# VectorE schedule of the gated feed-forward stage: order of work during the down projection, and the point at which PSUM banks 4 to 7 are handed over

A Trainium2 kernel in raw Bass, reviewed for correctness before it was run.

## The reference

~~~python
import math
import jax, jax.numpy as jnp
from jax import lax
import numpy as np
D_MODEL = 1024
BATCH = 1
SEQ = 512
DEPTH = 1
HEAD_DIM = 64
D_MIX = D_MODEL
D_ATTN = D_MIX // 2
D_SGU = D_MIX - D_ATTN
N_ATTN_HEADS = D_ATTN // HEAD_DIM
N_SGU_GROUPS = D_SGU // HEAD_DIM
SGU_GROUP_DIM = D_SGU // N_SGU_GROUPS
D_IN_PROJ = 3 * D_ATTN + 2 * D_SGU
DILATED_BRANCHES = ((128, 1), (512, 4), (2048, 16))
SGU_CHUNK = 128
D_FF = 4 * D_MODEL
N_REL_BUCKETS = 32
REL_MAX_DISTANCE = 1024
RMS_EPS = 1e-6
LN_EPS = 1e-5
NEG_INF = -1e30
def rms_norm(x, g):
    xf = x.astype(jnp.float32)
    y = xf * lax.rsqrt(jnp.mean(xf * xf, axis=-1, keepdims=True) + RMS_EPS)
    return (y * g.astype(jnp.float32)).astype(x.dtype)
def layer_norm(x, g, b):
    xf = x.astype(jnp.float32)
    mu = jnp.mean(xf, axis=-1, keepdims=True)
    xc = xf - mu
    y = xc * lax.rsqrt(jnp.mean(xc * xc, axis=-1, keepdims=True) + LN_EPS)
    return (y * g.astype(jnp.float32) + b.astype(jnp.float32)).astype(x.dtype)
def t5_bucket(rel):
    half = N_REL_BUCKETS // 2
    max_exact = half // 2
    ret = jnp.where(rel > 0, half, 0)
    n = jnp.abs(rel)
    nf = jnp.maximum(n, 1).astype(jnp.float32)
    large = max_exact + (jnp.log(nf / max_exact) / math.log(REL_MAX_DISTANCE / max_exact)
                         * (half - max_exact)).astype(jnp.int32)
    large = jnp.minimum(large, half - 1)
    return ret + jnp.where(n < max_exact, n, large)
def dilated_window_branch(q, k, v, rel_bias, window, dil):
    B, S, H, Dh = q.shape
    half = window // (2 * dil)
    blk = half
    L = S // dil
    nb = -(-L // blk)
    Lp = nb * blk
    def to_blocks(t):
        t = t.reshape(B, L, dil, H, Dh).transpose(0, 2, 1, 3, 4)
        t = jnp.pad(t, ((0, 0), (0, 0), (0, Lp - L), (0, 0), (0, 0)))
        return t.reshape(B, dil, nb, blk, H, Dh)
    def neighbourhood(t):
        tp = jnp.pad(t, ((0, 0), (0, 0), (1, 1), (0, 0), (0, 0), (0, 0)))
        return jnp.concatenate([tp[:, :, :-2], tp[:, :, 1:-1], tp[:, :, 2:]], axis=3)
    qb = to_blocks(q)
    kw = neighbourhood(to_blocks(k))
    vw = neighbourhood(to_blocks(v))
    q_local = jnp.arange(blk)
    k_local = jnp.arange(3 * blk) - blk
    rel = k_local[None, :] - q_local[:, None]
    bias = rel_bias[t5_bucket(rel * dil)].astype(jnp.float32)
    k_idx = jnp.arange(nb)[:, None] * blk + k_local[None, :]
    valid = (jnp.abs(rel) <= half)[None] & ((k_idx >= 0) & (k_idx < L))[:, None, :]
    s = jnp.einsum('brnqhd,brnkhd->brnhqk', qb, kw).astype(jnp.float32)
    s = s + bias.transpose(2, 0, 1)
    s = jnp.where(valid[:, None], s, NEG_INF)
    m = jnp.max(s, axis=-1, keepdims=True)
    p = jnp.exp(s - m)
    den = jnp.sum(p, axis=-1, keepdims=True)
    o = jnp.einsum('brnhqk,brnkhd->brnqhd', (p / den).astype(v.dtype), vw)
    lse = (m + jnp.log(den))[..., 0].transpose(0, 1, 2, 4, 3)
    o = o.reshape(B, dil, Lp, H, Dh)[:, :, :L].transpose(0, 2, 1, 3, 4).reshape(B, S, H, Dh)
    lse = lse.reshape(B, dil, Lp, H)[:, :, :L].transpose(0, 2, 1, 3).reshape(B, S, H)
    return o, lse
def dilated_attention(q, k, v, rel_bias):
    outs, lses = [], []
    for window, dil in DILATED_BRANCHES:
        o, l = dilated_window_branch(q, k, v, rel_bias, window, dil)
        outs.append(o)
        lses.append(l)
    w = jax.nn.softmax(jnp.stack(lses, axis=0), axis=0)
    return jnp.einsum('ibsh,ibshd->bshd', w.astype(q.dtype), jnp.stack(outs, axis=0))
def spatial_gating(u, v, ln_g, ln_b, w_s, b_s):
    B, S, _ = u.shape
    nc = S // SGU_CHUNK
    v = layer_norm(v, ln_g, ln_b).reshape(B, nc, SGU_CHUNK, N_SGU_GROUPS, SGU_GROUP_DIM)
    mixed = jnp.einsum('gts,bnsgc->bntgc', w_s, v) + b_s.T[None, None, :, :, None]
    return u * mixed.reshape(B, S, D_SGU)
def hybrid_layer(x, g_pre_mix, w_in, sgu_ln_g, sgu_ln_b, sgu_w, sgu_b, w_out, g_post_mix,
                 g_pre_ffn, w_ff1, w_ff2, g_post_ffn, rel_bias):
    B, S, _ = x.shape
    h = rms_norm(x, g_pre_mix)
    z = h @ w_in
    q, k, v, zu, zv = jnp.split(
        z, [D_ATTN, 2 * D_ATTN, 3 * D_ATTN, 3 * D_ATTN + D_SGU], axis=-1)
    q = q.reshape(B, S, N_ATTN_HEADS, HEAD_DIM) * (HEAD_DIM ** -0.5)
    k = k.reshape(B, S, N_ATTN_HEADS, HEAD_DIM)
    v = v.reshape(B, S, N_ATTN_HEADS, HEAD_DIM)
    attn = dilated_attention(q, k, v, rel_bias).reshape(B, S, D_ATTN)
    sgu = spatial_gating(jax.nn.gelu(zu), jax.nn.gelu(zv), sgu_ln_g, sgu_ln_b, sgu_w, sgu_b)
    mix = jnp.concatenate([attn, sgu], axis=-1) @ w_out
    x = x + rms_norm(mix, g_post_mix)
    h = rms_norm(x, g_pre_ffn)
    f = jnp.square(jax.nn.relu(h @ w_ff1)) @ w_ff2
    return x + rms_norm(f, g_post_ffn)
def first_inputs(seed: int = 0) -> dict:
    key = jax.random.key(seed)
    ks = jax.random.split(key, 16)
    f32 = jnp.float32
    def nrm(k, shape, scale):
        return jax.random.normal(k, shape, f32) * scale
    def gain(k, shape):
        return 1.0 + 0.05 * jax.random.normal(k, shape, f32)
    return {
        "x": jax.random.normal(ks[0], (BATCH, SEQ, D_MODEL), f32),
        "g_pre_mix": gain(ks[1], (DEPTH, D_MODEL)),
        "w_in": nrm(ks[2], (DEPTH, D_MODEL, D_IN_PROJ), D_MODEL ** -0.5),
        "sgu_ln_g": gain(ks[3], (DEPTH, D_SGU)),
        "sgu_ln_b": nrm(ks[4], (DEPTH, D_SGU), 0.02),
        "sgu_w": nrm(ks[5], (DEPTH, N_SGU_GROUPS, SGU_CHUNK, SGU_CHUNK), SGU_CHUNK ** -0.5),
        "sgu_b": gain(ks[6], (DEPTH, N_SGU_GROUPS, SGU_CHUNK)),
        "w_out": nrm(ks[7], (DEPTH, D_MIX, D_MODEL), D_MIX ** -0.5),
        "g_post_mix": gain(ks[8], (DEPTH, D_MODEL)),
        "g_pre_ffn": gain(ks[9], (DEPTH, D_MODEL)),
        "w_ff1": nrm(ks[10], (DEPTH, D_MODEL, D_FF), D_MODEL ** -0.5),
        "w_ff2": nrm(ks[11], (DEPTH, D_FF, D_MODEL), D_FF ** -0.5),
        "g_post_ffn": gain(ks[12], (DEPTH, D_MODEL)),
        "rel_bias": nrm(ks[13], (N_REL_BUCKETS, N_ATTN_HEADS), 0.5),
    }
def first_block(x, g_pre_mix, w_in, sgu_ln_g, sgu_ln_b, sgu_w, sgu_b, w_out, g_post_mix,
              g_pre_ffn, w_ff1, w_ff2, g_post_ffn, rel_bias):
    for layer in range(DEPTH):
        x = hybrid_layer(x, g_pre_mix[layer], w_in[layer], sgu_ln_g[layer], sgu_ln_b[layer],
                         sgu_w[layer], sgu_b[layer], w_out[layer], g_post_mix[layer],
                         g_pre_ffn[layer], w_ff1[layer], w_ff2[layer], g_post_ffn[layer],
                         rel_bias)
    return x
DEPTH_2 = 2
CHUNK = 64
EPS = 1e-6
D_CONV = D_MODEL // 2
N_CONV_GROUPS = 4
CONV_WIDTH = 31
D_POOL = D_MODEL // 2
POOL_WINDOWS = (2, 4, 8, 16)
N_POOL_GROUPS = len(POOL_WINDOWS)
POOL_GROUP = D_POOL // N_POOL_GROUPS
HG_HEADS = 8
HG_DK = D_MODEL // HG_HEADS
HG_DV = HG_DK
D_HG = HG_HEADS * HG_DK
D_FF_2 = -(-8 * D_MODEL // (3 * 256)) * 256
N_EVEN = (DEPTH_2 + 1) // 2
N_ODD = DEPTH_2 // 2
def rmsnorm(x, g):
    xf = x.astype(jnp.float32)
    y = xf * lax.rsqrt(jnp.mean(xf * xf, axis=-1, keepdims=True) + EPS)
    return (y * g.astype(jnp.float32)).astype(x.dtype)
def layernorm(x, g, b):
    xf = x.astype(jnp.float32)
    mu = jnp.mean(xf, axis=-1, keepdims=True)
    var = jnp.mean(jnp.square(xf - mu), axis=-1, keepdims=True)
    y = (xf - mu) * lax.rsqrt(var + EPS)
    return (y * g.astype(jnp.float32) + b.astype(jnp.float32)).astype(x.dtype)
def swiglu_ffn(h, w1, w3, w2):
    return (jax.nn.silu(h @ w1) * (h @ w3)) @ w2
def conv_pool_mixer(h, w_in, dw_w, dw_b, ln_g, ln_b, pool_w, pool_scale, w_out):
    B, T, _ = h.shape
    z = h @ w_in
    a_val = z[..., :D_CONV]
    a_gate = z[..., D_CONV:2 * D_CONV]
    u = z[..., 2 * D_CONV:]
    a = a_val * jax.nn.sigmoid(a_gate)
    a = lax.conv_general_dilated(
        a, dw_w[:, None, :].astype(a.dtype), window_strides=(1,),
        padding=[(CONV_WIDTH - 1, 0)],
        dimension_numbers=('NWC', 'WIO', 'NWC'),
        feature_group_count=D_CONV) + dw_b
    a = jax.nn.silu(layernorm(a, ln_g, ln_b))
    ug = u.reshape(B, T, N_POOL_GROUPS, POOL_GROUP)
    cs = jnp.cumsum(ug.astype(jnp.float32), axis=1)
    cs = jnp.pad(cs, ((0, 0), (1, 0), (0, 0), (0, 0)))
    t = jnp.arange(T)
    means = []
    for g, w in enumerate(POOL_WINDOWS):
        lo = jnp.maximum(t + 1 - w, 0)
        s = cs[:, 1:, g] - cs[:, lo, g]
        cnt = jnp.minimum(t + 1, w).astype(jnp.float32)[:, None]
        means.append(s / cnt)
    pooled = jnp.stack(means, axis=2)
    d = (pooled - ug.astype(jnp.float32)).astype(u.dtype)
    p = jnp.einsum('btgc,gcd->btgd', d, pool_w).reshape(B, T, D_POOL) * pool_scale
    return jnp.concatenate([a, p], axis=-1) @ w_out
def hgrn2_mixer(h, w_in, lb, gn_g, w_out):
    B, T, _ = h.shape
    NC = T // CHUNK
    z = h @ w_in
    q, f_raw, i, g = jnp.split(z, 4, axis=-1)
    f = lb + (1.0 - lb) * jax.nn.sigmoid(f_raw.astype(jnp.float32))
    log_f = jnp.log(f)
    k = 1.0 - f
    def to_chunks(a, dh):
        a = a.astype(jnp.float32).reshape(B, NC, CHUNK, HG_HEADS, dh)
        return a.transpose(1, 0, 3, 2, 4)
    qc = to_chunks(q, HG_DK)
    kc = to_chunks(k, HG_DK)
    vc = to_chunks(i, HG_DV)
    bc = jnp.cumsum(to_chunks(log_f, HG_DK), axis=3)
    tril = jnp.tril(jnp.ones((CHUNK, CHUNK), dtype=bool))
    def step(S, inp):
        qt, kt, vt, bt = inp
        diff = bt[:, :, :, None, :] - bt[:, :, None, :, :]
        decay = jnp.exp(jnp.where(tril[:, :, None], diff, -jnp.inf))
        scores = jnp.einsum('bhtk,bhsk,bhtsk->bhts', qt, kt, decay)
        o = (jnp.einsum('bhts,bhsv->bhtv', scores, vt)
             + jnp.einsum('bhtk,bhkv->bhtv', qt * jnp.exp(bt), S))
        b_last = bt[:, :, -1:, :]
        S = (jnp.exp(b_last[:, :, 0, :])[..., None] * S
             + jnp.einsum('bhsk,bhsv->bhkv', kt * jnp.exp(b_last - bt), vt))
        return S, o
    S0 = jnp.zeros((B, HG_HEADS, HG_DK, HG_DV), jnp.float32)
    _, o = lax.scan(step, S0, (qc, kc, vc, bc))
    o = o.transpose(1, 0, 3, 2, 4).reshape(B, T, HG_HEADS, HG_DV)
    o = o * lax.rsqrt(jnp.mean(o * o, axis=-1, keepdims=True) + EPS)
    o = o * gn_g.astype(jnp.float32).reshape(HG_HEADS, HG_DV)
    o = o.reshape(B, T, D_HG).astype(h.dtype) * jax.nn.silu(g)
    return o @ w_out
def second_inputs(seed: int = 0) -> dict:
    key = jax.random.key(seed)
    ks = jax.random.split(key, 20)
    nrm = lambda k, shape, s: jax.random.normal(k, shape, jnp.float32) * s
    gain = lambda k, shape: 1.0 + 0.05 * jax.random.normal(k, shape, jnp.float32)
    d_in0 = 2 * D_CONV + D_POOL
    return {
        "x": jax.random.normal(ks[0], (BATCH, SEQ, D_MODEL), jnp.float32),
        "norm_mix_g": gain(ks[1], (DEPTH_2, D_MODEL)),
        "norm_ffn_g": gain(ks[2], (DEPTH_2, D_MODEL)),
        "final_g": gain(ks[3], (D_MODEL,)),
        "cp_w_in": nrm(ks[4], (N_EVEN, D_MODEL, d_in0), D_MODEL ** -0.5),
        "cp_dw_w": nrm(ks[5], (N_EVEN, CONV_WIDTH, D_CONV), CONV_WIDTH ** -0.5),
        "cp_dw_b": nrm(ks[6], (N_EVEN, D_CONV), 0.01),
        "cp_ln_g": gain(ks[7], (N_EVEN, D_CONV)),
        "cp_ln_b": nrm(ks[8], (N_EVEN, D_CONV), 0.01),
        "cp_pool_w": nrm(ks[9], (N_EVEN, N_POOL_GROUPS, POOL_GROUP, POOL_GROUP), POOL_GROUP ** -0.5),
        "cp_pool_scale": gain(ks[10], (N_EVEN, D_POOL)),
        "cp_w_out": nrm(ks[11], (N_EVEN, D_CONV + D_POOL, D_MODEL), (D_CONV + D_POOL) ** -0.5),
        "hg_w_in": nrm(ks[12], (N_ODD, D_MODEL, 4 * D_HG), D_MODEL ** -0.5),
        "hg_lb_logits": nrm(ks[13], (DEPTH_2, D_HG), 0.1),
        "hg_gn_g": gain(ks[14], (N_ODD, D_HG)),
        "hg_w_out": nrm(ks[15], (N_ODD, D_HG, D_MODEL), D_HG ** -0.5),
        "ffn_w1": nrm(ks[16], (DEPTH_2, D_MODEL, D_FF_2), D_MODEL ** -0.5),
        "ffn_w3": nrm(ks[17], (DEPTH_2, D_MODEL, D_FF_2), D_MODEL ** -0.5),
        "ffn_w2": nrm(ks[18], (DEPTH_2, D_FF_2, D_MODEL), D_FF_2 ** -0.5),
    }
def second_block(x, norm_mix_g, norm_ffn_g, final_g, cp_w_in, cp_dw_w, cp_dw_b,
              cp_ln_g, cp_ln_b, cp_pool_w, cp_pool_scale, cp_w_out, hg_w_in,
              hg_lb_logits, hg_gn_g, hg_w_out, ffn_w1, ffn_w3, ffn_w2):
    p = jax.nn.softmax(hg_lb_logits.astype(jnp.float32), axis=0)
    lower_bounds = jnp.cumsum(p, axis=0) - p[0:1]
    h = x
    for layer in range(DEPTH_2):
        hn = rmsnorm(h, norm_mix_g[layer])
        j = layer // 2
        if layer % 2 == 0:
            mix = conv_pool_mixer(hn, cp_w_in[j], cp_dw_w[j], cp_dw_b[j], cp_ln_g[j],
                                  cp_ln_b[j], cp_pool_w[j], cp_pool_scale[j], cp_w_out[j])
        else:
            mix = hgrn2_mixer(hn, hg_w_in[j], lower_bounds[layer], hg_gn_g[j], hg_w_out[j])
        h = h + mix
        h = h + swiglu_ffn(rmsnorm(h, norm_ffn_g[layer]), ffn_w1[layer], ffn_w3[layer], ffn_w2[layer])
    return rmsnorm(h, final_g)
def setup_inputs(seed=0):
    out = dict(first_inputs(seed))
    for name, value in second_inputs(seed + 1).items():
        if name != "x":
            out[name + "_2"] = value
    return out
def reference(
    x, g_pre_mix, w_in, sgu_ln_g, sgu_ln_b, sgu_w, sgu_b, w_out, g_post_mix, g_pre_ffn, w_ff1,
    w_ff2, g_post_ffn, rel_bias, norm_mix_g_2, norm_ffn_g_2, final_g_2, cp_w_in_2, cp_dw_w_2,
    cp_dw_b_2, cp_ln_g_2, cp_ln_b_2, cp_pool_w_2, cp_pool_scale_2, cp_w_out_2, hg_w_in_2,
    hg_lb_logits_2, hg_gn_g_2, hg_w_out_2, ffn_w1_2, ffn_w3_2, ffn_w2_2,
):
    x = first_block(
        x, g_pre_mix, w_in, sgu_ln_g, sgu_ln_b, sgu_w, sgu_b, w_out, g_post_mix, g_pre_ffn,
        w_ff1, w_ff2, g_post_ffn, rel_bias,
    )
    return second_block(
        x, norm_mix_g_2, norm_ffn_g_2, final_g_2, cp_w_in_2, cp_dw_w_2, cp_dw_b_2, cp_ln_g_2,
        cp_ln_b_2, cp_pool_w_2, cp_pool_scale_2, cp_w_out_2, hg_w_in_2, hg_lb_logits_2,
        hg_gn_g_2, hg_w_out_2, ffn_w1_2, ffn_w3_2, ffn_w2_2,
    )
_drawn_inputs = setup_inputs
def setup_inputs(seed=0):
    import zlib
    import numpy as np
    out = dict(_drawn_inputs(seed))
    spreads = {}
    factors = {'sgu_ln_b': 4.551,
     'cp_dw_b_2': 8.0,
     'cp_ln_g_2': 3.489,
     'cp_ln_b_2': 8.0,
     'cp_pool_scale_2': 2.801,
     'hg_gn_g_2': 3.664}
    for name, (base, spread) in spreads.items():
        noise = np.random.default_rng([zlib.crc32(name.encode()), seed]).standard_normal(out[name].shape)
        drawn = base * np.exp(spread * noise) if base else spread * noise
        out[name] = __import__('jax').numpy.asarray(drawn.astype(out[name].dtype))
    for name, factor in factors.items():
        out[name] = (out[name] * factor).astype(out[name].dtype)
    return out
~~~

## The kernel before

This version passed the check below.

Parts that the change does not touch are left out, as marked.

~~~python
import math
from contextlib import ExitStack
import numpy as np
import concourse.bass as bass
from concourse import mybir
ALU = mybir.AluOpType
ACT = mybir.ActivationFunctionType
F32 = mybir.dt.float32
F32R = mybir.dt.float32r
I32 = mybir.dt.int32
P = 128
SEQ = 512
D = 1024
KT = D // P
TT = SEQ // P
HEAD_DIM = 64
D_ATTN = D // 2
PAIRS = D_ATTN // P
N_HEADS = D_ATTN // HEAD_DIM
SGU_TILES = (D - D_ATTN) // P
D_FF = 4 * D
D_FF_2 = -(-8 * D // (3 * 256)) * 256
TAPS = 31
PAD = TAPS - 1
PHASES = 4
GROUP = P // PHASES
SHIFTS = -(-(TAPS + PHASES - 1) // PHASES)
LAG = SHIFTS - 1
POOL_WINDOWS = (2, 4, 8, 16)
POOL_PAD = 16
HG_HEADS = D // P
WIN = 128
LEVELS = [1, 2, 4, 8, 16, 32, 64]
HGOUT_ORDER = ((0, 0), (0, 2), (0, 4), (1, 0), (1, 2), (1, 4), (0, 6), (1, 6))
CPOUT_ORDER = ((0, 4), (0, 6), (1, 4), (1, 6), (0, 0), (0, 2), (1, 0), (1, 2))
OUT_ORDER = ((0, 0), (1, 0), (2, 0), (0, 1), (1, 1), (2, 1), (3, 0), (3, 1))
N_BUCKETS = 32
REL_MAX = 1024
BRANCHES = ((128, 1), (512, 4), (2048, 16))
SKEW = SEQ + SEQ - P
COPIES = 16
LOG_TABLES = "natural_log_exp_and_others"
EXP_TABLES = "exp_and_others"
GELU_CUBE = 0.044715
GELU_SCALE = math.sqrt(2.0 / math.pi)
RING = 4
COLS = 512
AHEAD = 2
FFN_GROUPS = D_FF // COLS
GLU_GROUPS = D_FF_2 // 256
U_ZV = 0
U_QKV = U_ZV + 4
U_WOUT = U_QKV + 4 * PAIRS
U_FFN = U_WOUT + 8
U_CPIN = U_FFN + 8 * FFN_GROUPS
U_CPOUT = U_CPIN + 12
U_GLU = [U_CPOUT + 8, 0]
U_HGIN = U_GLU[0] + 6 * GLU_GROUPS
U_HGOUT = U_HGIN + 4 * HG_HEADS
U_GLU[1] = U_HGOUT + 8
UNITS = U_GLU[1] + 6 * GLU_GROUPS
FORMS = 7
TAGS = ("y1", "u2", "u3", "p5", "c11", "c12", "c21")
SUM_OF = {1: 2, 2: 3, 3: 1, 5: 4}
HALF = SEQ // 2
SLOTS = 12
BLOCKS = 2 * (GLU_GROUPS - 2)
PAIRS_IN_LOOP = 3
LATER_UNITS = 8 + 2 * BLOCKS + 4 * (PAIRS_IN_LOOP + 1)
N_LOOP, N_TURN = 2 * FORMS + 1, 4 * FORMS + 8
SLOTS_USED = N_LOOP + PAIRS_IN_LOOP * N_TURN + 5 * FORMS
DOWN_SLOTS = 8 * (PAIRS_IN_LOOP + 1)
TAIL = 1 + 4 * PAIRS_IN_LOOP
# ... lines 74 to 79 left out
def block_slot(j):
    if j == 0:
        return 0
    if j == TAIL + 4:
        return block_slot(j - 1) + FORMS
    return N_LOOP + N_TURN * ((j - 1) // 4) + FORMS * ((j - 1) % 4)
def form_slot(layer, n):
    order = list(range(8, SLOTS))
# ... lines 88 to 98 left out
VECTORS = (("g_pre_mix", 8), ("g_post_mix", 8), ("g_pre_ffn", 8), ("g_post_ffn", 8),
# ... lines 100 to 102 left out
COL = {}
for _name, _n in VECTORS:
    COL[_name] = sum(n for _, n in VECTORS[:len(COL)])
N_VEC = sum(n for _, n in VECTORS)
LINE = 32
# ... lines 108 to 176 left out
def build(nc, x, w, vec, sgu_w, sgu_b, rel_bias, dw_w, pool_w, ident_c, onehot_c, lnmult_c,
# ... lines 178 to 180 left out
    with ExitStack() as ctx:
        def sb(name, shape, dt=F32, scope=ctx):
            return scope.enter_context(nc.sbuf_tensor(name, shape, dt))
        def sem(name):
            return ctx.enter_context(nc.semaphore(name))
# ... lines 186 to 321 left out
        ps = ctx.enter_context(nc.psum_tensor("ps", [P, 8, 512], F32))
# ... lines 323 to 406 left out
        tokens_hi = sem("tokens_hi")
        tokens_lo = sem("tokens_lo")
        sums_ready = sem("sums_ready")
        form_hi = sem("form_hi")
# ... lines 411 to 516 left out
        def _(sp):
# ... lines 518 to 602 left out
            def glu(layer):
# ... lines 604 to 622 left out
                def after_block(j, half, i=None):
                    n = BLOCKS * layer + j
                    if half:
                        sp.wait_ge(form_lo, at(i, 4 * FORMS, FORMS * n + FORMS))
                    else:
                        sp.wait_ge(sums_ready, at(i, 16, 4 * n + 3))
# ... lines 629 to 692 left out
        def _(pool):
# ... lines 694 to 755 left out
            def glu_lo(layer):
                first = U_GLU[layer]
                def down_low(i):
                    for d in range(8):
                        n = N_LOOP + 4 * FORMS + d
                        s = form_slot(layer, n)
                        u = first + 22 + d // 2
# ... lines 763 to 768 left out
                with pool.Fori(0, PAIRS_IN_LOOP) as i:
                    down_low(i)
                pool.sem_inc(unit_lo, LATER_UNITS - 8)
                for j in range(6):
                    lo_part(first + LATER_UNITS + j)
# ... lines 774 to 792 left out
        def _(act):
# ... lines 794 to 1132 left out
            def glu(layer):
# ... lines 1134 to 1145 left out
                def slot_free(n, i):
                    if n < 4:
                        act.wait_ge(tokens_lo, FORMS * layer + 4)
                    elif n < SLOTS:
                        act.wait_ge(unit_begun, first + 6 + (n - 4) // 2)
# ... lines 1151 to 1222 left out
                def during_down(gate_before, y, i=None):
                    silu_tile(gate_before, i)
                    for f in range(FORMS):
                        high(y, f, i)
                def last_unit(j):
# ... lines 1228 to 1254 left out
                split(first, 5)
                for f in range(FORMS):
                    high(0, f)
                for d in range(3):
                    down_high(FORMS, d)
                up_silu(1, 0)
                token_hi(4)
# ... lines 1262 to 1267 left out
                for d in range(3, 6):
                    down_high(FORMS, d)
                silu_first(0)
                down_high(FORMS, 6)
                silu_second(0)
                down_high(FORMS, 7)
                during_down(0, 1)
                with act.Fori(0, PAIRS_IN_LOOP) as i:
                    during_up(1, 2, None, i)
                    during_gate(2, 3, 1, i)
                    during_up(3, 4, 2, i)
                    ahead_of_down(4, N_LOOP + 4 * FORMS, 3, i)
                    during_down(4, 5, i)
                during_up(TAIL, TAIL + 1)
                during_gate(TAIL + 1, TAIL + 2, TAIL)
                during_up(TAIL + 2, TAIL + 3, TAIL + 1)
                during_gate(TAIL + 3, TAIL + 4, TAIL + 2)
                act.sem_inc(unit_hi, LATER_UNITS - 8)
                last_unit(0)
                silu_tile(TAIL + 3)
# ... lines 1288 to 1324 left out
            def core(n, units, before_it, following=None):
                L = len(LEVELS)
# ... lines 1327 to 1400 left out
        def _(pe):
# ... lines 1402 to 1750 left out
            def glu(layer, n):
                first, stage = U_GLU[layer], f"glu{layer}"
                downs = [[("d", h, m) for m in range(4)] for h in range(2)]
                def products(j, slots_before, i=None):
                    for f in range(FORMS):
                        s = form_slot(layer, block_slot(j) + f)
                        b = part_bank(layer, j, TAGS[f])
                        x_hi, x_lo = rounded_tokens(f)
                        pe.wait_ge(form_lo, at(i, 4 * FORMS, FORMS * (BLOCKS * layer + j) + f + 1))
                        if j == 0:
                            pe.wait_ge(tokens_lo, FORMS * layer + f + 1)
                        pe.wait_ge(drained[b], part_nth(layer, j, i, TAGS[f]) - 1)
                        for k in range(4):
# ... lines 1764 to 1802 left out
                products(0, 0)
                down_pair(FORMS, 0, 0, lambda kt: pe.wait_ge(ghid_lo, 4 * layer + kt + 1))
                with pe.Fori(0, PAIRS_IN_LOOP) as i:
                    products(1, 2, i)
                    for j in range(2, 5):
                        products(j, 1, i)
                    down_pair(N_LOOP + 4 * FORMS, 8, i + 1, parts_made(0, i), i)
                products(TAIL, 2)
                for j in range(TAIL + 1, TAIL + 5):
                    products(j, 1)
                pe.sem_inc(unit_begun, LATER_UNITS - 8 - 1)
                made = parts_made(4 * PAIRS_IN_LOOP)
                for q in range(4):
# ... lines 1816 to 1835 left out
            def core(n, dense, before_it, between=((4, 6), (6, 9), (9, 12), (12, 15), (15, 17), (17, 19), (19, 21), (21, 23),
                                                   (23, 26), (26, 32))):
                L = len(LEVELS)
# ... lines 1839 to 1939 left out
        def _(dve):
# ... lines 1941 to 1976 left out
            def post_normed(i, rs_n, gain, name):
                dve.wait_ge(rs_half, i + 1)
                dve.sem_inc(sq_used, i + 1)
                dve.scalar_tensor_tensor(out=acc[:, 0, first_cols], in0=acc[:, 0, first_cols], scalar=col(gain, 0),
                                         in1=rs[:, first_cols], op0=ALU.mult, op1=ALU.mult).then_inc(post_half, 1)
# ... lines 1982 to 2020 left out
            def rel_rows():
# ... lines 2022 to 2025 left out
                dve.wait_ge(rel_made, 2)
                dve.sem_inc(drained[7], 1)
            def scaled(k):
                b = banks.bank("start", ("tmp", k % 2))
# ... lines 2030 to 2052 left out
            dve.wait_ge(h32_ready, KT)
            dve.sem_inc(drained[4], 1)
            dve.wait_ge(h32_lo, KT)
            for b in (5, 6):
                dve.sem_inc(filled[b], 1)
                dve.sem_inc(drained[b], 1)
            dve.wait_ge(filled[5], nth("small", "taps"))
            dve.tensor_copy(taps[:, 0:TAPS, :], bank("small", "taps")[:, 0:4 * TAPS].rearrange("p (t j) -> p t j", j=4))\
# ... lines 2061 to 2077 left out
            dve.wait_ge(sgu_step, 4)
            dve.sem_inc(drained[4], 1)
            sum_tiles(gsum[:, :], sgu_vt, lambda m: dve.wait_ge(sgu_sq, m + 1), gsum_step, 3)
            for e in range(2):
# ... lines 2082 to 2085 left out
            dve.wait_ge(sgu_step, 8)
            dve.sem_inc(drained[7], 1)
            def qk_low(e, p):
                own, other = own_rows(e), own_rows(1 - e)
# ... lines 2090 to 2096 left out
                if e:
                    dve.wait_ge(qk_lo, p * 4 + 4)
                    dve.sem_inc(drained[0], 1)
                    dve.sem_inc(drained[1], 1)
            qk_low(0, 0)
            for j in range(2):
# ... lines 2103 to 2314 left out
            def taps_released(d):
                dve.wait_ge(tap_done[d], (TAPS + 1) // 2 + 1)
                for b in (banks.bank("cpin", ("even", d)), banks.bank("cpin", ("odd", d))):
                    dve.sem_inc(filled[b], 1)
                    dve.sem_inc(drained[b], 1)
            gate_in(0, 1)
            value_in(0, 1)
# ... lines 2322 to 2349 left out
            dve.wait_ge(cln_step, 4)
            dve.sem_inc(drained[b], 1)
            sum_tiles(csum[:, :], csq, lambda j: dve.wait_ge(cln_sq, j + 1), csum_step, 3)
            dve.wait_ge(crs_ready, 1)
# ... lines 2354 to 2366 left out
            def glu(layer, finish):
# ... lines 2368 to 2378 left out
                                             scalar=col("norm_ffn_g_2", KT * layer + k), in1=spread,
                                             op0=ALU.mult, op1=ALU.mult).then_inc(tokens_made, 1)
                def token_one():
                    token_step(n1[:, :, HALF:], n1[:, :, HALF:], n1[:, :, 0:HALF], ALU.subtract, 9)
                def token_two():
                    token_step(t2[:, :, :], n2[:, :, HALF:], n1[:, :, HALF:], ALU.subtract, 10)
                def last_token_sum():
                    token_step(t4, n2[:, :, 0:HALF], t2[:, :, :], ALU.subtract, 11)
                def token_lo(f):
                    hi, lo = rounded_tokens(f)
                    dve.wait_ge(tokens_hi, FORMS * layer + f + 1)
                    if f == 4:
                        dve.wait_ge(tokens_hi, FORMS * layer + 6)
                    if f == 6:
                        dve.wait_ge(tokens_made, 12 * layer + 12)
                    dve.tensor_tensor(lo, token_source(f), hi.bitcast(F32), ALU.subtract).then_inc(tokens_lo, 1)
                def up_drain(g, i):
                    dve.wait_ge(filled[i], nth(stage, ("m", i), g))
                    dve.tensor_tensor(gate[:, i, :], ps[:, i, :], rs[:, :], ALU.mult).then_inc(drained[i], 1)
                    dve.wait_ge(filled[2 + i], nth(stage, ("m", 2 + i), g))
                    dve.tensor_tensor(ghid[:, i, :], ps[:, 2 + i, :], rs[:, :], ALU.mult).then_inc(drained[2 + i], 1)
                def up_hidden(g):
                    for i in range(2):
                        dve.wait_ge(drained[2 + i], nth(stage, ("m", 2 + i), g))
                        dve.wait_ge(silu_ready, 4 * layer + 2 * g + i + 1)
                        dve.tensor_tensor(ghid[:, i, :], silu[:, i, :], ghid[:, i, :], ALU.mult).then_inc(ghid_ready, 1)
                def up_lo(g):
                    for i in range(2):
                        dve.wait_ge(ghid_ready, 4 * layer + 2 * g + i + 1)
                        dve.wait_ge(ghid_hi, 4 * layer + 2 * g + i + 1)
                        dve.tensor_tensor(m_lo[:, 2 * g + i, :], ghid[:, i, :], m_hi[:, 2 * g + i, :].bitcast(F32),
                                          ALU.subtract).then_inc(ghid_lo, 1)
                def weight_sum(j, k, i=None):
                    a11, a21, a12, a22 = raw_parts(layer, j)
                    s1, s2, s3, s4 = (in_tiles(wsums[:, n, :]) for n in range(4))
                    out, in0, in1, op = {1: (s1, a21, a22, ALU.add), 2: (s2, s1, a11, ALU.subtract),
                                         3: (s3, a11, a21, ALU.subtract), 4: (s4, a12, s2, ALU.subtract)}[k]
                    if k == 1:
                        for half in range(2):
                            u = first + block_unit(j) + half
                            dve.wait_ge(unit_in[u % RING], at(i, 96, 32 * (u // RING + 1)))
                    if k in (2, 4):
                        dve.wait_ge(sums_ready, at(i, 16, 4 * (BLOCKS * layer + j) + k // 2))
                    dve.tensor_tensor(out, in0, in1, op).then_inc(sums_ready, 1)
                def low(j, f, i=None):
                    n = block_slot(j) + f
                    s = form_slot(layer, n)
                    dve.wait_ge(form_hi, at(i, N_TURN, SLOTS_USED * layer + n + 1))
                    if f in SUM_OF:
                        dve.wait_ge(sums_ready, at(i, 16, 4 * (BLOCKS * layer + j) + SUM_OF[f]))
                    dve.tensor_tensor(in_tiles(lo_slot(s)), form_source(layer, j, f), in_tiles(hi_slot(s)).bitcast(F32),
                                      ALU.subtract).then_inc(form_lo, 1)
                def first_down_low(d):
                    n = FORMS + d
                    s = form_slot(layer, n)
                    u = first + 10 + d // 2
                    dve.wait_ge(form_hi, SLOTS_USED * layer + n + 1)
                    dve.tensor_tensor(lo_slot(s), raw[:, u % RING, d % 2, :], hi_slot(s).bitcast(F32), ALU.subtract)\
                        .then_inc(down_lo, 1)
                def group_of(j):
                    return (GLU_GROUPS - 2) * layer + j // 2
                def filled_part(j, tag, i):
                    dve.wait_ge(filled[part_bank(layer, j, tag)], part_nth(layer, j, i, tag))
                def drained_part(j, tag, i):
                    dve.wait_ge(drained[part_bank(layer, j, tag)], part_nth(layer, j, i, tag))
                def add_u2(j, i=None):
                    filled_part(j, "u2", i)
                    drained_part(j, "y1", i)
                    dve.tensor_tensor(u2[:, :], part(layer, j, "u2"), y1[:, :], ALU.add)\
                        .then_inc(drained[part_bank(layer, j, "u2")], 1)
                def add_u3(j, i=None):
                    filled_part(j, "u3", i)
                    drained_part(j, "u2", i)
                    dve.tensor_tensor(u3[:, :], part(layer, j, "u3"), u2[:, :], ALU.add)\
                        .then_inc(drained[part_bank(layer, j, "u3")], 1)
                def add_p5(j, i=None):
                    filled_part(j, "p5", i)
                    drained_part(j, "u3", i)
                    kept = ghid if j % 2 else gate
                    if j % 2 == 0 and group_of(j):
                        dve.wait_ge(part_silu, at(i, 4, 2 * group_of(j)))
                    dve.tensor_tensor(kept[:, 1, HALF:], part(layer, j, "p5"), u3[:, :], ALU.add)
                    dve.tensor_tensor(u4[:, :], part(layer, j, "p5"), u2[:, :], ALU.add)\
                        .then_inc(drained[part_bank(layer, j, "p5")], 1)
                def add_c12(j, i=None):
                    filled_part(j, "c12", i)
                    drained_part(j, "p5", i)
                    kept = ghid if j % 2 else gate
                    dve.tensor_tensor(kept[:, 0, HALF:], part(layer, j, "c12"), u4[:, :], ALU.add)\
                        .then_inc(drained[part_bank(layer, j, "c12")], 1)
                def add_c21(j, i=None):
                    filled_part(j, "c21", i)
                    kept = ghid if j % 2 else gate
                    dve.tensor_tensor(kept[:, 1, 0:HALF], part(layer, j, "c21"), u3[:, :], ALU.add)\
                        .then_inc(drained[part_bank(layer, j, "c21")], 1)
                def gated_c11(j, i=None):
                    filled_part(j, "c11", i)
                    dve.wait_ge(part_silu, at(i, 4, 2 * group_of(j) + 1))
                    dve.tensor_tensor(ghid[:, 0, 0:HALF], part(layer, j, "c11"), silu[:, 0, 0:HALF], ALU.mult)\
                        .then_inc(drained[part_bank(layer, j, "c11")], 1)
                def gated_c12(j, i=None):
                    drained_part(j, "c12", i)
                    dve.tensor_tensor(ghid[:, 0, HALF:], ghid[:, 0, HALF:], silu[:, 0, HALF:], ALU.mult).then_inc(part_hid, 1)
                def gated_tile(j, i=None):
                    drained_part(j, "c21", i)
                    dve.wait_ge(part_silu, at(i, 4, 2 * group_of(j) + 2))
                    dve.tensor_tensor(ghid[:, 1, :], ghid[:, 1, :], silu[:, 1, :], ALU.mult).then_inc(part_hid, 1)
                def hidden_low(j, t, i=None):
                    kt = 4 + t if j == TAIL + 4 else 2 * (j // 2 % 2) + t
                    dve.wait_ge(part_hid, at(i, 4, 2 * group_of(j) + t + 1))
                    dve.wait_ge(part_hi, at(i, 4, 2 * group_of(j) + t + 1))
                    dve.tensor_tensor(m_lo[:, kt, :], ghid[:, t, :], m_hi[:, kt, :].bitcast(F32), ALU.subtract)\
                        .then_inc(part_lo, 1)
                def during_up(x, y, gate_before=None, i=None):
                    if gate_before is not None:
                        add_c21(gate_before, i)
                    weight_sum(y, 1, i)
                    weight_sum(y, 2, i)
                    low(y, 0, i)
                    weight_sum(y, 3, i)
                    low(y, 1, i)
                    add_u2(x, i)
                    low(y, 2, i)
                    weight_sum(y, 4, i)
                    add_u3(x, i)
                    low(y, 3, i)
                    add_p5(x, i)
                    low(y, 4, i)
                    low(y, 5, i)
                    gated_c11(x, i)
                    low(y, 6, i)
                    add_c12(x, i)
                    gated_c12(x, i)
                def during_gate(x, y, up_before, i=None):
                    add_c21(up_before, i)
                    weight_sum(y, 1, i)
                    weight_sum(y, 2, i)
                    gated_tile(up_before, i)
                    low(y, 0, i)
                    weight_sum(y, 3, i)
                    hidden_low(up_before, 0, i)
                    low(y, 1, i)
                    add_u2(x, i)
                    hidden_low(up_before, 1, i)
                    low(y, 2, i)
                    weight_sum(y, 4, i)
                    add_u3(x, i)
                    low(y, 3, i)
                    add_p5(x, i)
                    low(y, 4, i)
                    low(y, 5, i)
                    low(y, 6, i)
                    add_c12(x, i)
                def down_tile(turn, k):
                    h, m = k // 4, k % 4
                    dve.wait_ge(filled[4 + m], nth(stage + "down", ("d", h, m), turn))
                    dve.tensor_tensor(xT[:, k, :], xT[:, k, :], ps[:, 4 + m, :], ALU.add).then_inc(drained[4 + m], 1)
                def during_down(turn, y, gate_before, i=None):
                    add_c21(gate_before, i)
                    weight_sum(y, 1, i)
                    weight_sum(y, 2, i)
                    low(y, 0, i)
                    weight_sum(y, 3, i)
                    low(y, 1, i)
                    low(y, 2, i)
                    weight_sum(y, 4, i)
                    low(y, 3, i)
                    for k in range(4):
                        down_tile(turn, k)
                    for f in range(4, FORMS):
                        low(y, f, i)
                    for k in range(4, KT):
                        down_tile(turn, k)
                dve.wait_ge(rs_spread, 1 + layer)
                normed_tokens()
                dve.wait_ge(rs_ready, 6 + 2 * layer)
                if layer == 0:
                    token_one()
                    up_drain(0, 0)
                    token_two()
                    up_drain(0, 1)
                else:
                    up_drain(0, 0)
                    up_drain(0, 1)
                    token_one()
                    token_two()
                token_lo(0)
                up_hidden(0)
                token_lo(1)
                up_lo(0)
                last_token_sum()
                weight_sum(0, 1)
                weight_sum(0, 2)
                token_lo(2)
                token_lo(3)
                low(0, 0)
                weight_sum(0, 3)
                low(0, 1)
                low(0, 2)
                weight_sum(0, 4)
                up_drain(1, 0)
                low(0, 3)
                up_drain(1, 1)
                low(0, 4)
                low(0, 5)
                token_lo(4)
                add_u2(0)
                token_lo(5)
                for k in range(4):
                    dve.sem_inc(filled[4 + k], 1)
                add_u3(0)
                low(0, 6)
                token_lo(6)
                first_down_low(0)
                first_down_low(1)
                up_hidden(1)
                add_p5(0)
                up_lo(1)
                first_down_low(2)
                first_down_low(3)
                dve.wait_ge(tokens_lo, FORMS * layer + 6)
                for k in range(4):
                    dve.sem_inc(drained[4 + k], 1)
                add_c12(0)
                for d in range(4, 8):
                    first_down_low(d)
                during_down(0, 1, 0)
                with dve.Fori(0, PAIRS_IN_LOOP) as i:
                    during_up(1, 2, None, i)
                    during_gate(2, 3, 1, i)
                    during_up(3, 4, 2, i)
                    add_c21(3, i)
                    gated_tile(3, i)
                    hidden_low(3, 0, i)
                    add_u2(4, i)
                    hidden_low(3, 1, i)
                    add_u3(4, i)
                    add_p5(4, i)
                    add_c12(4, i)
                    during_down(i + 1, 5, 4, i)
                during_up(TAIL, TAIL + 1)
                during_gate(TAIL + 1, TAIL + 2, TAIL)
                during_up(TAIL + 2, TAIL + 3, TAIL + 1)
                during_gate(TAIL + 3, TAIL + 4, TAIL + 2)
                x = TAIL + 4
                add_c21(x - 1)
                add_u2(x)
                add_u3(x)
                add_p5(x)
                gated_c11(x)
                add_c12(x)
                gated_c12(x)
                add_c21(x)
                gated_tile(x)
                hidden_low(x, 0)
                hidden_low(x, 1)
                for k in range(KT):
                    down_tile(PAIRS_IN_LOOP + 1, k)
                finish(lambda k: down_tile(PAIRS_IN_LOOP + 2, k))
            glu(0, lambda make: tiles_for_norm(4, 6, make, "norm_mix_g_2", KT))
            dve.memset(score[:, :, :, :], 0.0).then_inc(set_up, 1)
            dve.wait_ge(set_up, 7)
            sum_rest(6)
            dve.wait_ge(rs_ready, 7)
            dve.wait_ge(masks_in, 16 * 2)
            def f_cols(n):
                dve.tensor_copy(fcol[:, :], tile_of(hcol, n))\
                    .then_inc(fcol_ready, 1)
            f_cols(0)
            def drain_head(n, tiles):
                for m in tiles:
                    dst = (qh, sgf, iT, gT)[m]
                    dve.wait_ge(filled[m], nth("hgin", ("m", m), n))
                    dve.tensor_tensor(dst[:, :], ps[:, m, :], rs[:, :], ALU.mult).then_inc(drained[m], 1)
            def keys(n):
                dve.wait_ge(sgf_ready, n + 1)
                dve.wait_ge(fcol_ready, n + 1)
                dve.tensor_scalar(kk[:, :], sgf[:, :], fcol[:, 2:3], fcol[:, 0:1], ALU.mult, ALU.add).then_inc(kk_ready, 1)
            def gate_of(n):
                dve.wait_ge(fcol_ready, n + 1)
                dve.tensor_copy(gcol[:, :], fcol[:, 3:4]).then_inc(gcol_ready, 1)
                dve.wait_ge(drained[3], nth("hgin", ("m", 3), n))
                dve.wait_ge(sgg_ready, n + 1)
                dve.tensor_tensor(gs[:, :], gT[:, :], sgg[:, :], ALU.mult).then_inc(gs_ready, 1)
            def head_out(n):
                dve.wait_ge(hrs_ready, n + 1)
                dve.wait_ge(gcol_ready, n + 1)
                dve.wait_ge(gs_ready, n + 1)
                dve.scalar_tensor_tensor(out=hn[:, :], in0=bank("hg", "o"), scalar=gcol[:, :], in1=hrs[:, :],
                                         op0=ALU.mult, op1=ALU.mult).then_inc(drained[6], 1)
                dve.wait_ge(drained[6], nth("hg", "o", n))
                dve.tensor_tensor(ho[:, :], hn[:, :], gs[:, :], ALU.mult).then_inc(ho_ready, 1)
            def head_low(n):
                dve.wait_ge(ho_hi, n + 1)
                dve.tensor_tensor(tile_of(m_lo, n), ho[:, :], tile_of(m_hi, n).bitcast(F32), ALU.subtract).then_inc(ho_lo, 1)
            drain_head(0, (1, 3, 0, 2))
            keys(0)
            def core(n, before_it, last=False):
                L = len(LEVELS)
                if before_it is not None:
                    dve.wait_ge(filled[6], nth("hg", "o", before_it))
                dve.wait_ge(drained[0], nth("hgin", ("m", 0), n))
                dve.wait_ge(fT_ready, n + 1)
                dve.tensor_tensor(qd[:, :], qh[:, :], fT[:, :], ALU.mult).then_inc(qd_ready, 1)
                def double(i):
                    if i:
                        dve.wait_ge(spans_ready, n * L + i)
                    two = span(i).rearrange("p (n two) -> p n two", two=2)
                    whole = span(i + 1) if i + 1 < L else window_span
                    dve.tensor_tensor(whole.unsqueeze(2), two[:, :, 0:1], two[:, :, 1:2], ALU.mult)\
                        .then_inc(spans_ready, 1)
                def grow(i):
                    m = LEVELS[i]
                    two = span(i).rearrange("p (n two) -> p n two", two=2)
                    q_odd, k_even = levels(qd[:, :], m)[:, :, 1, :], levels(kk[:, :], m)[:, :, 0, :]
                    if i:
                        dve.wait_ge(spans_ready, n * L + i)
                        dve.wait_ge(grown, n * (2 * L) + 2 * i)
                    else:
                        dve.wait_ge(qd_ready, n + 1)
                        dve.wait_ge(kk_ready, n + 1)
                        dve.wait_ge(filled[7], nth("hg", "own", n))
                    dve.wait_ge(snap_ready, n * (3 * L) + 3 * i + 1)
                    dve.tensor_tensor(k_even, k_even, two[:, :, 1:2].broadcast_to([P, SEQ // (2 * m), m]), ALU.mult)\
                        .then_inc(grown, 1)
                    dve.wait_ge(snap_ready, n * (3 * L) + 3 * i + 3)
                    dve.tensor_tensor(q_odd, q_odd, two[:, :, 0:1].broadcast_to([P, SEQ // (2 * m), m]), ALU.mult)\
                        .then_inc(grown, 1)
                def place_own():
                    dve.wait_ge(filled[7], nth("hg", "own", n))
                    dve.sem_inc(placing, 1)
                    dve.copy_predicated(score[:, :, :, :].rearrange("p w h t -> p (w h) t"),
                                        diag[:, :].unsqueeze(1).broadcast_to([P, TT, P]),
                                        ps[:, 7, :].rearrange("p (w t) -> p w t", t=P)).then_inc(drained[7], 1)
                def place(i):
                    m = LEVELS[i]
                    b = banks.bank("hg", ("s", i))
                    if i:
                        dve.wait_ge(drained[banks.bank("hg", ("s", i - 1))], nth("hg", ("s", i - 1), n))
                    else:
                        dve.wait_ge(drained[7], nth("hg", "own", n))
                    dve.wait_ge(filled[b], nth("hg", ("s", i), n))
                    dve.sem_inc(placing, 1)
                    for h in range(2):
                        src = ps[:, b, 0:2 * P].rearrange("p (w h n m) -> p w h n m", w=2, h=2, m=m)[:, :, h, :, :]
                        msk = mask[:, i, h, :].rearrange("p (n m) -> p n m", m=m).unsqueeze(1)\
                            .broadcast_to([P, 2, 64 // m, m])
                        mm = dve.copy_predicated(placed(h, m), msk, src)
                    mm.then_inc(drained[b], 1)
                double(0)
                for i in range(L):
                    grow(i)
                    if i == 0:
                        place_own()
                    else:
                        place(i - 1)
                    if i + 1 < L:
                        double(i + 1)
                    if i == 1 and before_it is not None:
                        head_out(before_it)
                    if i == 2:
                        if before_it is not None:
                            dve.wait_ge(ho_ready, before_it + 1)
                        gate_of(n)
                    if i == 3:
                        if before_it is not None:
                            head_low(before_it)
                        if not last:
                            dve.wait_ge(gcol_ready, n + 1)
                            f_cols(n + 1)
                place(L - 1)
                dve.wait_ge(filled[7], nth("hg", "turn", n))
                dve.tensor_copy(turned[:, :, :], ps[:, 7, 0:2 * P].rearrange("p (w t) -> p w t", t=P))\
                    .then_inc(drained[7], 1)
                dve.wait_ge(filled[6], nth("hg", "u", n))
                for w_ in range(3):
                    u = ps[:, 6, w_ * P:(w_ + 1) * P]
                    if w_ == 0:
                        dve.tensor_copy(state[:, 0:P], u).then_inc(state_ready, 1)
                    else:
                        dve.wait_ge(state_ready, n * 3 + w_)
                        if w_ == 1:
                            dve.wait_ge(spans_ready, n * L + L)
                        dve.scalar_tensor_tensor(out=state[:, w_ * P:(w_ + 1) * P], in0=state[:, (w_ - 1) * P:w_ * P],
                                                 scalar=window_span[:, w_:w_ + 1], in1=u,
                                                 op0=ALU.mult, op1=ALU.add).then_inc(state_ready, 1)
                dve.wait_ge(state_ready, n * 3 + 3)
                dve.sem_inc(drained[6], 1)
                if not last:
                    dve.wait_ge(gs_ready, n + 1)
# ... lines 2769 to 2790 left out
def constants():
# ... lines 2792 to 2809 left out
    return {
# ... lines 2811 to 2816 left out
        "fold": np.ascontiguousarray(np.tile(np.eye(GROUP, dtype=np.float32), (PHASES, 1))),
    }
WEIGHTS = ("w_in", "w_out", "w_ff1", "w_ff2", "cp_w_in_2", "cp_w_out_2", "hg_w_in_2", "hg_w_out_2",
           "ffn_w1_2", "ffn_w3_2", "ffn_w2_2")
def kernel(**inputs):
# ... lines 2822 to 2825 left out
    def take(name, a):
        arrays[name] = np.ascontiguousarray(a)
        return nc.dram_tensor(name, arrays[name].shape, mybir.dt.from_np(arrays[name].dtype), kind="ExternalInput").ap()
# ... lines 2829 to 2846 left out
    scratch = nc.dram_tensor("bias_rows", (N_HEADS, COPIES, 1025), F32, kind="Internal").ap()
    phased = nc.dram_tensor("conv_phases", (4, P, SEQ), F32, kind="Internal").ap()
    out = nc.dram_tensor("out_0", (SEQ, D), F32, kind="ExternalOutput").ap()
# ... lines 2850 to 2853 left out
~~~

## The change

The change reorders VectorE's stream so that TensorE waits less for PSUM banks 4 to 7. In `during_down`, the four residual additions of the first output half run before the fourth weight sum and the fourth low part, so the second half can start filling those banks earlier. At the start of `glu`, banks 4 to 7 are released as soon as the token forms are split, ahead of the low parts of the first down weights. The arithmetic and the semaphore totals stay as they were.

~~~diff
--- before.py
+++ after.py
@@ -2540,13 +2540,12 @@
                     low(y, 0, i)
                     weight_sum(y, 3, i)
                     low(y, 1, i)
                     low(y, 2, i)
-                    weight_sum(y, 4, i)
-                    low(y, 3, i)
                     for k in range(4):
                         down_tile(turn, k)
-                    for f in range(4, FORMS):
+                    weight_sum(y, 4, i)
+                    for f in range(3, FORMS):
                         low(y, f, i)
                     for k in range(4, KT):
                         down_tile(turn, k)
                 dve.wait_ge(rs_spread, 1 + layer)
@@ -2588,18 +2587,18 @@
                     dve.sem_inc(filled[4 + k], 1)
                 add_u3(0)
                 low(0, 6)
                 token_lo(6)
+                dve.wait_ge(tokens_lo, FORMS * layer + 6)
+                for k in range(4):
+                    dve.sem_inc(drained[4 + k], 1)
                 first_down_low(0)
                 first_down_low(1)
                 up_hidden(1)
                 add_p5(0)
                 up_lo(1)
                 first_down_low(2)
                 first_down_low(3)
-                dve.wait_ge(tokens_lo, FORMS * layer + 6)
-                for k in range(4):
-                    dve.sem_inc(drained[4 + k], 1)
                 add_c12(0)
                 for d in range(4, 8):
                     first_down_low(d)
                 during_down(0, 1, 0)
~~~

## The check

The check is the build for the chip, then a run in the instruction-level simulator with its race detector on. The run must end, and the outputs must be finite and agree with the reference within bounds. The ways it can end:

A. it passes
B. a data race: two accesses to the same memory (SBUF, PSUM or DRAM) that nothing orders, a PSUM bank conflict among them
C. a semaphore race: a wait that different increments can meet, or an increment or clear that is not ordered with a wait and can change what the wait sees
D. deadlock or hang: instructions wait on each other for ever, whether the build finds the cycle, the simulator stops, or the run times out
E. NaN or inf turns up in an output or on the way
F. wrong values: finite, but they differ from the reference by more than the check allows
G. a read of memory that was never written or still holds another tile's data, or an access out of bounds
H. the build refuses the kernel: no space, an operand or instruction that the hardware rules do not allow, or a check of the builder such as low-precision accumulation
I. the chip stops the program with an error

## The review, before the run

Only VectorE's order changes. No operand, increment amount or wait threshold differs, so the questions are order, early release and circular waits.

**Early release of `drained[4..7]`.** The placeholder use of these banks is `sem_inc(filled[4 + k], 1)` after `token_lo(5)`, then `sem_inc(drained[4 + k], 1)` behind `wait_ge(tokens_lo, FORMS * layer + 6)`. The old position gave more than the wait states. `up_lo(1)` waited on `ghid_ready` from `up_hidden(1)`, which follows `token_lo(6)` on the same engine. In the new position only six low parts are known complete, and `token_lo(6)` may still be running.

That matters only if form 6 reads banks 4 to 7. The definition of `t4` is left out, so this is inferred:
- Forms 4 and 5 appear to be the halves of `n2`. It has 4 x 512 columns, exactly four banks.
- `token_lo(4)` waits for `tokens_hi` of 6. That fits VectorE and ScalarE having to avoid the same banks of `n2`.
- The threshold 6 ends the life of forms 4 and 5.
- `n2` would fill all four banks, leaving `t4` no room there while form 4 is still needed.

The PSUM page of the Trainium skill says that two engines on one bank and quadrant collide even at different columns, so this placement deserves the least trust.

Other readers of `n2` are finished. `token_two` and `last_token_sum` precede the wait on `tokens_made` of `12*layer+12` inside `token_lo(6)`. ScalarE's reads are covered by the `tokens_hi` waits.

**What TensorE may now do sooner.** `down_pair(FORMS, 0, 0, ...)` still gates each hidden tile on `ghid_lo` of `4*layer+kt+1`, and `up_lo(1)` still supplies tiles 2 and 3. The old release already preceded `first_down_low(4..7)` and did not wait for 2 and 3 to complete. TensorE must therefore already wait on `down_lo` for the weights.

**Bank ledger.** The old release followed `add_u3(0)` and `add_p5(0)`. Those parts cannot lie in banks 4 to 7, or the old version would have hung. No increment of `drained[4..7]` changes order with another. The real fill comes after TensorE sees the placeholder drained, so increments stay in one chain per bank.

**`during_down`, circular wait.** `down_tile(turn, 0..3)` now precedes `weight_sum(y, 4)` and `low(y, 3)`, so half 0 must not need either one.
- Hidden tiles: at turn 0, `up_lo(0)` and `up_lo(1)` are done. In the loop, `hidden_low(1, ...)` and `hidden_low(3, ...)` precede it.
- Down weights: `first_down_low(0..7)` is done at turn 0. In the loop GpSimd makes the low parts. ScalarE's visible first turn makes all eight high parts before `during_down`, and `ahead_of_down` appears to do so in the loop.
- Bank release: `add_c21(gate_before)` still comes first, after the other additions of that block.
- TensorE calls `products` for block `y` only after `down_pair`, so `form_lo` of `y` cannot gate half 0.
- Four banks for eight output tiles force half 0 to finish before half 1. Half 1 needs only the drains now made sooner.

ScalarE may stop at `high(y, 5)` until the fourth sum exists, but nothing TensorE needs for half 0 lies behind that.

**Counts per trip.** `sums_ready` still rises in order 1, 2, 3, 4. `weight_sum(y, 4)` waits for `4n+2`, and `low(y, 5)` for `4n+4`. `form_lo` still rises f = 0..6: three before the tiles, four after, where it was four and three. `low(y, 3)` needs sum 1, already made. Eight drains per turn remain, two per bank.

**Buffer reuse.** SP's `after_block` uses `sums_ready` of `4n+3` and `form_lo` of `FORMS*n+FORMS`. `low(y, 0)` still precedes sum 3. All readers of the second raw unit still precede the seventh low part.

**Numerics and operands.** Each `xT` tile receives the same additions in the same turn order. No new access pattern, dtype or uninitialised read appears. `down_tile` still has one PSUM input.

Chances: A 89%, B 4%, C 2%, D 3%, E 0.3%, F 0.7%, G 0.5%, H 0.3%, I 0.2%.
Forecast: A

## The result

The version failed with a data race.

~~~text
RaceCondition: Single-core race (core 0)
WRITE(wsums) without proper synchronization with prior op READ(wsums) which is DVE instruction #710, but this WRITE is only synchronized with DVE instructions through #709.
Prior Instruction I-12751 : DVE TensorTensor wait:S[sums_ready]>=5 out=[dt.float32r@wlo_set+1024:[[4096, 128], [1, 512]]] in=[dt.float32@wsums_set:[[2048, 128], [1, 512]], dt.float32@whi_set+1024:[[4096, 128], [1, 512]]] op=AluOpType.subtract  update:S[form_lo]++1
Current Instruction I-12778 : DVE TensorTensor wait:S[unit_in1]>=R[DVE_tmp_12774] out=[dt.float32@wsums_set:[[2048, 128], [1, 512]]] in=[dt.float32@raw_set+128:[[4096, 128], [256, 4], [1, 128]], dt.float32@raw_set+1152:[[4096, 128], [256, 4], [1, 128]]] op=AluOpType.add  update:S[sums_ready]++1
~~~

## The repair

A later version passed the same check. Against the failing version:

~~~diff
--- before.py
+++ after.py
@@ -2535,22 +2535,25 @@
                     dve.tensor_tensor(xT[:, k, :], xT[:, k, :], ps[:, 4 + m, :], ALU.add).then_inc(drained[4 + m], 1)
                 def during_down(turn, y, gate_before, i=None):
                     add_c21(gate_before, i)
                     weight_sum(y, 1, i)
                     weight_sum(y, 2, i)
                     low(y, 0, i)
                     weight_sum(y, 3, i)
                     low(y, 1, i)
                     low(y, 2, i)
-                    for k in range(4):
-                        down_tile(turn, k)
+                    down_tile(turn, 0)
+                    down_tile(turn, 1)
                     weight_sum(y, 4, i)
-                    for f in range(3, FORMS):
+                    low(y, 3, i)
+                    down_tile(turn, 2)
+                    down_tile(turn, 3)
+                    for f in range(4, FORMS):
                         low(y, f, i)
                     for k in range(4, KT):
                         down_tile(turn, k)
                 dve.wait_ge(rs_spread, 1 + layer)
                 normed_tokens()
                 dve.wait_ge(rs_ready, 6 + 2 * layer)
                 if layer == 0:
                     token_one()
                     up_drain(0, 0)
~~~

## Why

**The two instructions.** The prior read waits on `sums_ready` >= 5. In `low` that threshold is `4 * (BLOCKS * layer + j) + SUM_OF[f]`, and `BLOCKS` is 18. So 5 = 4*1 + 1, which gives layer 0, block 1 and `SUM_OF[f]` = 1, hence f = 3. The read is `low(1, 3)` in `during_down(0, 1, 0)`, and it reads `s1`, at offset 0 of `wsums`.

The write is an add into offset 0 of `wsums`, so it is a `weight_sum` with k = 1. Its wait threshold sits in a register, so it is inside the `Fori`. The first such write there is `weight_sum(2, 1, i)`, called from `during_up(1, 2, None, i)`. With `1: (s1, a21, a22, ALU.add)` every block uses the same `s1`; there is no second copy.

**What orders them.** Both run on VectorE, and the race detector does not accept program order as proof of completion. Some wait that VectorE passes in between must imply that `low(1, 3)` is done. When k is 1, `weight_sum` waits only on `unit_in`, and by the tool's message that does not cover it.

In the version before, the order was `weight_sum(y, 4)`, `low(y, 3)`, tiles 0..3, low parts 4..6, tiles 4..7. Each of tiles 4..7 waits on `filled[4 + m]` for the second half. TensorE can refill a bank only after `drained[4 + m]` from tile m of the first half. So passing tiles 4..7 proved VectorE complete through tile 3, and `low(y, 3)` came before that.

The change put `low(y, 3)` after tile 3. The order became tiles 0..3, `weight_sum(1, 4)`, `low(1, 3)`, low parts 4..6, tiles 4..7. The TensorE round trip now proves completion only through tile 3. `low(1, 5)` waits on `sums_ready` >= 8, which adds `weight_sum(1, 4)`, and nothing goes further.

The message numbers the read, `low(1, 3)`, as #710. If separate waits are not counted, `weight_sum(1, 4)`, directly before it, is #709. That matches "only synchronized with DVE instructions through #709".

The other routines do not depend on the tiles. In `during_up` and `during_gate`, `low(y, 3)` precedes `add_p5`, and `add_c12` later waits for that drain with `drained_part(j, "p5", i)`.

**The repair.** The deciding lines move `low(y, 3, i)` ahead of `down_tile(turn, 2)` and `down_tile(turn, 3)`. Tiles 6 and 7 wait for banks 6 and 7 to be refilled, which needs the drains of tiles 2 and 3, and those now follow the read. This restores a real chain through TensorE, so it cures the race and does not merely silence it. `weight_sum(y, 4)` moves with `low(y, 3)`, but its own completion was already covered by `low(y, 5)`. Running tiles 0 and 1 first keeps part of the earlier hand-over.

The second hunk of the change, the earlier release of `drained[4..7]`, is untouched by the repair. The later version passes with it, so it is not the cause.

**Not settled.** TensorE's wait inside `down_pair` and SP's waits are left out above, so the chain through the drains is inferred from the bank ledger, the message and the passing repair. The same shape occurs from `low(5, 3)` in the loop to the next `weight_sum` with k = 1. The tool reported one pair of instructions, so no result is shown for that case on its own.

## On a chip

Harm on a chip looks unlikely. Seven VectorE instructions (low parts 4..6 and tiles 4..7) lie between the read and the overwrite in an in-order queue, and the VectorE page of the Trainium skill reports that one intervening instruction removed the measured same-engine read-after-write hazard. That measurement does not cover a write after a read, and no chip run is shown, so this is an inference.

## The review in hindsight

The review missed the race and gave B 4%. Under counts it says "`low(y, 3)` needs sum 1, already made." That checks only that the read follows its write, and never asks when `s1` is written again.

Under buffer reuse it traced SP's raw units ("All readers of the second raw unit still precede the seventh low part") but left out `wsums`, the buffer whose reader had moved.

The circular-wait step says "Half 1 needs only the drains now made sooner." As an answer about progress that holds, but no step asked what else the drains proved. The same drains, coming back through `filled`, were VectorE's evidence that work placed before tiles 0..3 had finished. Moving `low(y, 3)` past tile 3 took it out of that evidence.

The visible code was enough to raise the doubt. `weight_sum` reuses `s1` for every block, and with k = 1 it waits only on `unit_in`. No VectorE wait after the moved `low(y, 3)` and before `during_up(1, 2, None, i)` names `form_lo`. The `sums_ready` wait of `low(y, 5)` reaches only as far as `weight_sum(y, 4)`.

The place it trusted least, the early release of banks 4 to 7, stayed in the version that passes.

## What to carry to other kernels

When instructions are reordered within VectorE, list for each moved read the next write to the same buffer, and name the wait or explicit drain between them that proves the read complete; the race detector does not take program order on VectorE as proof. A round trip through another engine (drain here, refill there, wait on filled here) can also be what orders the engine's own compute instructions placed before the drain (not a DMA it issued), so moving work past the drain can drop that order even though every count and threshold stays the same. Check single-copy temporaries at the boundary between routines, where the next block's first write may wait only on its own input.
